# A change to a kernel

A Trainium2 kernel in Tile. Each change is traced through the code before it is run; then its result is given, and at the end why.

## The inputs

From the reference program:

~~~python
D_MODEL = 1024
BATCH = 1
SEQ = 256
DEPTH = 1
N_META = 16
CHUNK = 128
Q_BLOCK = 128
PAD = CHUNK - N_META
D_SSD = 2 * D_MODEL
SSD_HEAD_DIM = 64
H_SSD = D_SSD // SSD_HEAD_DIM
SSD_GROUPS = 4
D_STATE = 128
CONV_K = 4
CONV_DIM = D_SSD + 2 * SSD_GROUPS * D_STATE
H_ATT = 16
ATT_HEAD_DIM = 64
D_ATT = H_ATT * ATT_HEAD_DIM
N_COLS = D_SSD + CONV_DIM + H_SSD + D_ATT + 3 * D_ATT + H_ATT + 2 * D_MODEL
EPS = 1e-6
DEPTH_2 = 2
CONV_CH = 512
N_HEADS = 8
HEAD_DIM = 64
ATTN_CH = N_HEADS * HEAD_DIM
D_MIX = CONV_CH + ATTN_CH
D_IN = 2 * CONV_CH + 3 * ATTN_CH
CONV_K_2 = 31
GRID_W = 64
WIN_R = 8
WIN_C = 16
Q_CB = 16
N_CB = GRID_W // Q_CB
BAND_C = Q_CB + WIN_C
D_FF = 2816
N_EXPERTS = 8
TOP_K = 2
D_FF_EXPERT = 3584
MOE_BLK = 128
N_DENSE = (DEPTH_2 + 1) // 2
N_MOE = DEPTH_2 // 2
D_PLE = 256
LN_EPS = 1e-5
DEEPNORM_ALPHA = (2.0 * DEPTH_2) ** 0.25
DEEPNORM_BETA = (8.0 * DEPTH_2) ** -0.25
_drawn_inputs = setup_inputs
def setup_inputs(seed=0):
    out = dict(first_inputs(seed))
    for name, value in second_inputs(seed + 1).items():
        if name != "x":
            out[name + "_2"] = value
    return out
def setup_inputs(seed=0):
    import zlib
    import numpy as np
    out = dict(_drawn_inputs(seed))
    spreads = {}
    factors = {'b_in_2': 5.729,
     'conv_b_2': 5.953,
     'conv_ln_g_2': 7.331,
     'conv_ln_b_2': 14.11,
     'rpb_2': 64.0,
     'ple_gate_b_2': 25.535,
     'b_out_2': 3.403}
    for name, (base, spread) in spreads.items():
        noise = np.random.default_rng([zlib.crc32(name.encode()), seed]).standard_normal(out[name].shape)
        drawn = base * np.exp(spread * noise) if base else spread * noise
        out[name] = __import__('jax').numpy.asarray(drawn.astype(out[name].dtype))
    for name, factor in factors.items():
        out[name] = (out[name] * factor).astype(out[name].dtype)
    return out
~~~

## The kernel

This version passes the check below. Parts that the changes do not touch are left out, as marked.

~~~python
from contextlib import ExitStack
import numpy as np
import concourse.bass as bass
import concourse.tile as tile
from concourse import mybir
F32 = mybir.dt.float32
F32R = mybir.dt.float32r
BF16 = mybir.dt.bfloat16
I32 = mybir.dt.int32
AF = mybir.ActivationFunctionType
OP = mybir.AluOpType
AX = mybir.AxisListType
PSUM = bass.MemoryType.PSUM
P = 128
D = 1024
# ... lines 16 to 29 left out
NE = 8
FE = 3584
NJ = FE // 512
# ... lines 33 to 48 left out
def _stream1(w_in, w_ps, w_pa, w_out):
# ... lines 50 to 64 left out
    for j in range(4):
        u += _cols(w_in[:, O_G + D + 256 * j:O_G + D + 256 * (j + 1)])
# ... lines 67 to 69 left out
def _stream_mix(w, wo, pw, pg):
    u = _rows(pw, D)
# ... lines 72 to 83 left out
        u += _cols(w1[:, c:c + 256]) + _cols(w3[:, c:c + 256])
    t = np.concatenate([_kt(w2[:, :512]), _kt(w2[:, 512:])], 1)
    return u + [_flat(t[:, k:k + 4]) for k in range(0, 2 * KF, 4)]
def _stream_moe(w1, w3, w2):
    out = np.empty((NE, 6 * NJ, P, UNIT), np.float32)
    for e in range(NE):
        for j in range(NJ):
            c = slice(512 * j, 512 * j + 512)
            out[e, 6 * j:6 * j + 6] = (_rows(w1[e][:, c], 512) + _rows(w3[e][:, c], 512)
                                       + _rows(w2[e][c], 512))
    return out
def _consts():
    i = np.arange(P)
    ident = np.eye(P)
    tri = (i[:, None] <= i[None, :]) * 1.0
    stri = (i[:, None] < i[None, :]) * 1.0
    caus = np.where(i[None, :] > i[:, None], NEG, 0.0)
    sgn = np.where(i < 32, 1.0, -1.0)[:, None]
    iota = np.tile(i[None, :], (P, 1))
    e = np.arange(8)
    less = np.tile(((e[None, :] < e[:, None]) * 1.0).reshape(1, 64), (P, 1))
    return np.concatenate([ident, tri, stri, caus, sgn, iota, less], 1).astype(np.float32)
_, C_TRI, C_STRI, C_CAUS, C_SGN, C_IOTA, C_LESS = 0, 128, 256, 384, 512, 513, 641
N_CONST = 705
def _rpb_index():
    t = np.arange(256)
    r, c = t // 64, t % 64
    dr = r[None, :] - r[:, None] + 7
    dc = np.clip(c[None, :] - c[:, None] + 15, 0, 30)
    lo = np.clip(c - 8, 0, 48)[:, None]
    outside = (c[None, :] < lo) | (c[None, :] >= lo + 16)
    return dr, np.where(outside, 31, dc)
def _per_part(v):
    return np.ascontiguousarray(v.reshape(-1, P).T)
def _host(i):
    g = {k: np.asarray(v) for k, v in i.items()}
    a = {}
    w_in = g["w_in"][0]
    a["x"] = g["x"].reshape(NT, P, D)
    a["meta"] = g["meta_tokens"]
    a["ws"] = np.stack(_stream1(w_in, g["w_proj_ssd"][0], g["w_proj_att"][0], g["w_out"][0]))
    a["wdf"] = _flat(_kt(np.concatenate([w_in[:, O_DT:O_DT + 32], w_in[:, O_F:O_F + 16]], 1)))
    a["consts"] = _consts()
    cw = g["conv_w"][0]
    bdf = np.zeros((P, 1), np.float32)
    bdf[:32, 0] = g["dt_bias"][0]
    bdf[32:48, 0] = g["fgate_bias"][0]
    a["cols1"] = np.concatenate(
        [bdf, _per_part(g["conv_b"][0])] + [_per_part(cw[t]) for t in range(4)]
        + [_per_part(g["gate_bias"][0])], 1)
    a["rows1"] = np.concatenate([g["norm_pre"][0], g["ssd_norm"][0], g["norm_post"][0],
                                 g["a_log"][0], g["d_skip"][0]])[None]
    a["ws2"], a["cols2"], a["rows2"], a["rpb"], a["pT"] = [], [], [], [], []
    dr, dc = _rpb_index()
    for l in range(2):
        a["ws2"] += _stream_mix(g["w_in_2"][l], g["w_out_2"][l], g["ple_w_2"][l], g["ple_gate_w_2"][l])
        if l == 0:
            a["ws2"] += _stream_ffn(g["ffn_w1_2"][0], g["ffn_w3_2"][0], g["ffn_w2_2"][0])
        a["cols2"].append(np.concatenate(
            [_per_part(g["b_in_2"][l])] + [_per_part(g["conv_w_2"][l][t]) for t in range(31)]
            + [_per_part(g[n][l]) for n in ("conv_b_2", "conv_ln_g_2", "conv_ln_b_2")], 1))
        a["rows2"].append(np.stack([g[n][l] for n in ("b_out_2", "ln1_g_2", "ln1_b_2", "ple_gate_b_2",
                                                     "ln2_g_2", "ln2_b_2")]))
        t = np.pad(g["rpb_2"][l], ((0, 0), (0, 0), (0, 1)), constant_values=NEG)[:, dr, dc].reshape(4, 2, NT, P, NT * P)
        a["rpb"].append(t.transpose(0, 3, 1, 2, 4).reshape(4, P, 1024))
        a["pT"].append(_kt(np.ascontiguousarray(g["p_2"][l, 0].T)))
    a["ws2"], a["cols2"], a["rows2"], a["rpb"], a["pT"] = (
        np.stack(a[n]) for n in ("ws2", "cols2", "rows2", "rpb", "pT"))
    a["rows_in"] = np.stack([g["ln_in_g_2"], g["ln_in_b_2"]])
    a["wm"] = _stream_moe(g["moe_w1_2"][0], g["moe_w3_2"][0], g["moe_w2_2"][0])
    a["wr"] = np.concatenate([_flat(_kt(g["w_router_2"][0])), _per_part(g["ln2_g_2"][1]), _per_part(g["ln2_b_2"][1])], 1)
    return a
R_PRE, R_SSD, R_POST, R_AL = 0, 1024, 3072, 4096
def _steps(order):
    return [(e, order[:i].count(e)) for i, e in enumerate(order)]
def _moe_order(steps):
    out = []
    for i in range(len(steps) + 1):
        if i < len(steps):
            out += [(steps[i][0], 6 * steps[i][1] + t) for t in range(4)]
# ... lines 164 to 172 stand in the diff
        self.parts = [[t.rearrange("p (k c) -> p k c", c=width) for t in p] for p in parts]
        self.n = UNIT // width
    def __call__(self, k, c=slice(None)):
        i, k = divmod(k, self.n // len(self.parts))
        return [t[:, k, c] for t in self.parts[i]]
class Kern:
    def __init__(self, tc, ctx, A, nring=(3, 3)):
        self.tc, self.nc, self.A, self.ctx = tc, tc.nc, A, ctx
        nc = self.nc
        self.dram = ctx.enter_context(tc.tile_pool(name="dram", bufs=1, space=bass.MemoryType.DRAM))
        self.const = ctx.enter_context(tc.tile_pool(name="const", bufs=1))
        self.rawp = ctx.enter_context(tc.tile_pool(name="rawp", bufs=nring[0]))
        self.splp = ctx.enter_context(tc.tile_pool(name="splp", bufs=HALVES * nring[1]))
        self.small = ctx.enter_context(tc.tile_pool(name="small", bufs=2))
        self.ps = ctx.enter_context(tc.tile_pool(name="ps", bufs=1, space=PSUM))
        self.hold = ctx.enter_context(ExitStack())
        self.x1 = self.hold.enter_context(tc.tile_pool(name="hold", bufs=1, side="right")).tile([P, NT, D], F32, name="ha")
        self.raws, self.spls = [self.rawp] * nring[0], [self.splp] * (HALVES * nring[1])
        self.ahead, self.ready = 2, []
        self.srcs = [(A["ws"][i],) for i in range(A["ws"].shape[0])]
        self.srcs += [(A["ws2"][i],) for i in range(A["ws2"].shape[0])]
        if "wm" in A:
            self.srcs += [(A["wm"][0, u], e in WIDE) for e, u in _moe_order(STEPS)[:FIXED]]
    def load_ident(self):
        self.cst = self.const.tile([P, N_CONST], F32, name="cst")
        self.nc.scalar.dma_start(self.cst[:, :P], self.A["consts"][:, :P])
        self.ident = self.cst[:, :P]
    def load_consts(self):
        nc, c = self.nc, self.cst
        nc.sync.dma_start(c[:, P:], self.A["consts"][:, P:])
        self.tri = c[:, C_TRI:C_TRI + P]
        self.stri = c[:, C_STRI:C_STRI + P]
        self.sgn = c[:, C_SGN:C_SGN + 1]
        self.ones = self.const.tile([P, P], F32, name="ones")
        nc.gpsimd.memset(self.ones, 1.0)
        self.identb = self.const.tile([P, P], BF16, name="identb")
        nc.vector.tensor_copy(self.identb, self.ident)
        self.nidentb = self.const.tile([P, P], BF16, name="nidentb")
        nc.vector.tensor_scalar(self.nidentb, self.ident, -1.0, None, op0=OP.mult)
        self.causb = self.const.tile([P, P], BF16, name="causb")
        nc.vector.tensor_copy(self.causb, c[:, C_CAUS:C_CAUS + P])
        self.iota = c[:, C_IOTA:C_IOTA + P]
        self.less = c[:, C_LESS:C_LESS + 64].rearrange("p (e j) -> p e j", j=8)
    def bank(self, shape, name):
        return self.ps.tile(shape, F32, name=name, bufs=2 if name == "tp" else 3)
    def prepare(self, src, split=True):
        nc = self.nc
        raw = self.next_of(self.raws).tile([P, UNIT], F32, name="raw")
        nc.sync.dma_start(raw, src)
        out, w = [], UNIT // HALVES
        for i in range(HALVES if split else 0):
            splp = self.next_of(self.spls)
            hi = splp.tile([P, w], F32R, name="whi")
            lo = splp.tile([P, w], F32R, name="wlo")
            x = raw[:, w * i:w * i + w]
            nc.scalar.copy(hi, x)
            nc.vector.tensor_sub(lo, x, hi.bitcast(F32))
            out.append((hi, lo))
        return raw, out
    def next_of(self, pools):
        pools.append(pools.pop(0))
        return pools[-1]
    def rows_unit(self, width):
        while self.srcs and len(self.ready) <= self.ahead:
            self.ready.append(self.prepare(*self.srcs.pop(0)))
        return Unit(*self.ready.pop(0), width)
    def cols_unit(self):
        return self.rows_unit(256)
    def mm3(self, out, lhi, llo, rhi, rlo, start, stop):
        nc = self.nc
        nc.tensor.matmul(out, lhi, rhi, start=start, stop=False)
        nc.tensor.matmul(out, lhi, rlo, start=False, stop=False)
        nc.tensor.matmul(out, llo, rhi, start=False, stop=stop)
    def f_out(self, out, w, c, x, t0, t1):
        n = w.n
        for k in range(n):
            self.mm3(out, *w(k, slice(c, c + P)),
                     x[0][:, k, t0:t1], x[1][:, k, t0:t1], k == 0, k == n - 1)
    def t_out(self, outs, w, k0, x, t0, kall):
        n = w.n
# ... lines 253 to 267 left out
    def rstd(self, v, n=P):
        nc = self.nc
        y, t, p = (self.small.tile([P, 2], F32, name="rs_" + c)[:n, :v.shape[1]] for c in "ytp")
# ... lines 271 to 286 left out
    def row(self, pool, src, off, n, name, bufs=None, eng=None):
# ... lines 288 to 294 left out
    def rms_scale(self, x, n, width, scr, eps):
        nc = self.nc
        ss = self.small.tile([P, 1], F32, name="ss")[:n]
        nc.scalar.activation(scr, x, AF.Square, accum_out=ss)
        v = self.small.tile([P, 1], F32, name="ssv")[:n]
        nc.vector.tensor_scalar(v, ss, 1.0 / width, eps, op0=OP.mult, op1=OP.add)
        return self.rstd(v, n)
    def first_block(self):
        tc, nc, A = self.tc, self.nc, self.A
        with ExitStack() as ctx:
# ... lines 305 to 307 left out
            with tc.tile_pool(name="dts", bufs=1, side="right") as rp:
# ... lines 309 to 314 left out
            with tc.tile_pool(name="ssd", bufs=1, side="right") as sp:
                af = self.x1.rearrange("p a b -> p (a b)").rearrange("p (k t) -> p k t", t=NT * P)
                with tc.tile_pool(name="att", bufs=1) as ap:
# ... lines 318 to 328 left out
                for g in range(4):
# ... lines 330 to 333 left out
                    self.b1_ssd(sp, g, parts.pop(g), zw, y)
            self.rowp = self.hold.enter_context(tc.tile_pool(name="rows", bufs=1, side="right"))
# ... lines 336 to 338 left out
            with tc.tile_pool(name="mrg", bufs=1, side="right") as mp:
# ... lines 340 to 347 left out
    def b1_norm(self, u, others):
        tc, nc, A = self.tc, self.nc, self.A
        with tc.tile_pool(name="nrm", bufs=1, side="right") as pool:
            xs = []
            self.load_ident()
            xm = pool.tile([META, D], F32, name="xm")
            for tb in range(NT):
                x = pool.tile([P, D], F32, name=f"x{tb}")
                nc.sync.dma_start(x, A["x"][tb])
                xs.append((x, P, META + tb * P))
                if tb == 0:
                    g = self.row(pool, A["rows1"], R_PRE, D, "gpre", eng=nc.sync)
                    nc.sync.dma_start(xm, A["meta"])
                    xs.append((xm, META, 0))
            others()
            self.load_consts()
            for x, n, c0 in xs:
                xn = pool.tile([P, D], F32, name="xn", bufs=3)[:n]
                r = self.rms_scale(x, n, D, xn, EPS)
# ... lines 367 to 374 left out
    def b1_dt(self, sc, rp, u, raw, al):
# ... lines 376 to 382 left out
        with tc.tile_pool(name="dt", bufs=1, side="right") as pool:
# ... lines 384 to 409 left out
            for c, (a, b) in enumerate(cks):
# ... lines 411 to 416 left out
        sm = self.bank([P, 8, 32], "sm")
# ... lines 418 to 463 left out
        for src, dst, n, ck in ((nckn, self.rnck, 16, cks),
                                (acs[:, 1:], self.racs, 32, ((0, P), (P, 2 * P)))):
            tp = self.bank([P, TALL], "tp")
            for c, (a, b) in enumerate(ck):
                nc.tensor.transpose(tp[:n, a:b], src[:b - a, c], self.ident[:b - a, :b - a])
            t = rp.tile([32, TALL], F32, name="rows", bufs=2)[:n, :ck[-1][1]]
# ... lines 470 to 475 left out
        nc.scalar.activation(acc, ps, AF.Identity, bias=c[:, 1 + m:2 + m], scale=w[3])
# ... lines 477 to 482 left out
    def b1_xbc(self, sp, g, u):
# ... lines 484 to 498 left out
        for j in range(4):
# ... lines 500 to 505 left out
            xf.append(x)
        xt = sp.tile([P, 3, 512], F32, name="xt", bufs=2)
        for c, (a, b) in enumerate(cks):
# ... lines 509 to 514 left out
    def b1_z(self, sp, g, u):
        nc = self.nc
        zw = sp.tile([P, NT, 512], F32, name="zw", bufs=2)
        zp = [self.bank([P, 512], "acc") for _ in range(NT)]
# ... lines 519 to 580 left out
    def b1_qkv(self, ap, g, u):
# ... lines 582 to 590 left out
        for dst, t0 in ((q, META), (k, 0), (v, 0)):
            w = self.cols_unit()
            for j in range(2):
                acc = self.bank([P, TALL], "acc")[:, t0:]
                self.f_out(acc, w, j * P, u, t0, TALL)
                if dst is q:
# ... lines 597 to 601 left out
        for c, (s0, s1) in enumerate(cks):
# ... lines 603 to 614 left out
    def b1_att(self, ap, g, q, k, vt, z, a):
        nc = self.nc
        last = None
        for hd in range(5):
            if hd < 4:
                new = self.b1_logits(ap, g, hd, q, k)
            if last:
# ... lines 622 to 627 left out
                for tb, L in enumerate(last):
# ... lines 629 to 643 left out
    def b1_logits(self, ap, g, hd, q, k):
# ... lines 645 to 651 left out
        for tb in range(NT):
# ... lines 653 to 657 left out
            mx = self.small.tile([P, 1], F32, name="mx", bufs=4)
            nc.vector.tensor_tensor_reduce(out=L, in0=sp, in1=ck[:, :n], scale=1.0, scalar=3e38,
                                           op0=OP.add, op1=OP.min, accum_out=mx)
            sm = self.small.tile([P, 1], F32, name="smx", bufs=4)
# ... lines 662 to 664 left out
            out.append(L)
        return out
    def b1_merge(self, mp, yp, u, y, af, p1):
# ... lines 668 to 678 left out
        for j in range(4):
            ga = [mp.tile([P, T], F32, name="ga", bufs=4) for _ in range(2)]
# ... lines 681 to 691 left out
        outs = [[self.ps.tile([P, 512], F32, name="sm" if c * tb else "acc", bufs=3) for tb in range(NT)]
                for c in range(2)]
        gp = self.row(yp, A["rows1"], R_POST, D, "ylo", eng=nc.sync)
        xr = yp.tile([P, NT, D], F32, name="p1")
# ... lines 696 to 699 left out
        for some in ([(0, 0)], [(0, 4), (1, 0), (1, 4)]):
# ... lines 701 to 707 left out
        g, b = self.rowk(A["rows_in"], 0), self.rowk(A["rows_in"], D)
        hT = self.transposed()
        with tc.high_priority():
            for tb in range(NT):
                v = self.small.tile([P, 1], F32, name="ssv")
                nc.vector.tensor_add(v, ss[:, tb, 0:1], ss[:, tb, 1:2])
                nc.vector.tensor_scalar(v, v, 1.0 / D, EPS, op0=OP.mult, op1=OP.add)
# ... lines 715 to 722 left out
    def layer_norm(self, x, out, g, b, n=D, eps=LN_EPS):
        nc = self.nc
        k = n // 512
        st = self.small.tile([P, 2, 6], F32, name="lnst")
        for j in range(k):
            nc.vector.bn_stats(st[:, j], x[:, 512 * j:512 * j + 512])
        mv = self.small.tile([P, 2], F32, name="lnmv")
        nc.vector.bn_aggr(mv, st[:, :k].rearrange("p a b -> p (a b)"))
        v = self.small.tile([P, 1], F32, name="lnv")
        nc.vector.tensor_scalar(v, mv[:, 1:2], eps, None, op0=OP.add)
        r = self.rstd(v)
        if g is None:
# ... lines 735 to 747 left out
    def rowk(self, src, off, name="row"):
        return self.row(self.rowp, src, off, D, "row", bufs=2)
    def second_block(self, hT, out):
        tc, nc = self.tc, self.nc
        keep = self.ctx.enter_context(tc.tile_pool(name="keep2", bufs=1))
        h, other = self.x1, keep.tile([P, NT, D], F32, name="hb")
# ... lines 754 to 773 left out
    def ple_prod(self, l):
        phi, plo = self.p
        self.pw = self.hp.tile([P, NT, D], F32, name="pw")
        w = self.rows_unit(D)
# ... lines 778 to 787 left out
        else:
            self.pb = [self.row(self.hp, self.A["rows2"], (6 * l + 3) * D + 512 * c, 512, n)
                       for c, n in enumerate(("pT", "phi"))]
    def transposed(self):
        return tuple(self.hp.tile([P, KD, NT * P], F32R, name=n) for n in ("hhi", "hlo"))
    def mix(self, l, h, hT, h1):
# ... lines 794 to 796 left out
        with ExitStack() as ctx:
# ... lines 798 to 800 left out
            rows = [self.rowk(A["rows2"], (6 * l + j) * D) for j in range(3)]
# ... lines 802 to 827 left out
            def logits(hd):
                Ls.append(self.nb_logits(mp, hd, q, k, A["rpb"][l]))
            for j in range(2):
                for dst, c0 in ((q, 8), (k, 12)):
                    w = self.cols_unit()
                    for e in range(2):
# ... lines 834 to 836 left out
                        if dst is q:
# ... lines 838 to 847 left out
            vp = [self.bank([P, 512], "acc") for _ in range(NT)]
# ... lines 849 to 854 left out
            for hd in range(8):
                if hd + 2 < 8:
                    logits(hd + 2)
                self.nb_out(mp, hd, Ls.pop(0), v, cl, cat)
# ... lines 859 to 869 left out
            for tb in range(NT):
                nc.vector.scalar_tensor_tensor(r[:, tb], h[:, tb], ALPHA, rows[0], op0=OP.mult, op1=OP.add)
# ... lines 872 to 889 left out
            outs = [[self.ps.tile([P, 512], F32, name="sm" if c * tb else "acc", bufs=3) for tb in range(NT)]
                    for c in range(2)]
# ... lines 892 to 895 left out
            with tc.high_priority():
                for tb in range(NT):
# ... lines 898 to 900 left out
                    self.layer_norm(r[:, tb], h1[:, tb], rows[1], rows[2])
                    self.to_f(h1[:, tb], tb, nT)
            return nT
    def nb_logits(self, mp, hd, q, k, rpb):
# ... lines 905 to 911 left out
        for tb in range(NT):
# ... lines 913 to 915 left out
            mx = self.small.tile([P, 1], F32, name="mx", bufs=4)
# ... lines 917 to 919 left out
            sm = self.small.tile([P, 1], F32, name="smx", bufs=4)
# ... lines 921 to 923 left out
            out.append(L)
# ... lines 925 to 945 left out
    def ple(self, h, hT, r, pb):
        nc, A = self.nc, self.A
        with self.tc.tile_pool(name="ple", bufs=2, side="right") as pool:
            for c in range(2):
                outs = [self.bank([P, 512], "acc") for _ in range(NT)]
# ... lines 951 to 960 left out
    def dense(self, l, h, hT, h2):
        tc, nc, A = self.tc, self.nc, self.A
        T = NT * P
        with ExitStack() as ctx:
            fp = ctx.enter_context(tc.tile_pool(name="ffn", bufs=1, side="right"))
            r = h
            pb = self.rowk(A["rows2"], (6 * l + 3) * D)
            self.ple(h, hT, r, [pb[:, :512], pb[:, 512:]])
            g2 = self.rowk(A["rows2"], (6 * l + 4) * D)
            b2 = self.rowk(A["rows2"], (6 * l + 5) * D)
# ... lines 971 to 985 left out
            outs = [[self.ps.tile([P, 512], F32, name="sm" if c * tb else "acc", bufs=3) for tb in range(NT)]
                    for c in range(2)]
            for i, n in ((0, 8), (8, 8), (16, 8), (24, 8), (32, 12)):
                jobs = []
                for j in range(i, i + n, 4):
                    w = self.rows_unit(512)
                    for q in range(4):
                        c, k = divmod(j + q, KF)
                        jobs.append((outs[c], w, [(q, k, k == 0, k == KF - 1)]))
# ... lines 995 to 1004 left out
    def moe(self, l, h, hT, out):
        tc, nc, A = self.tc, self.nc, self.A
        mm = nc.tensor.matmul
        with ExitStack() as ctx:
            raw2 = ctx.enter_context(tc.tile_pool(name="raw2", bufs=2))
            mp = ctx.enter_context(tc.tile_pool(name="moe", bufs=1))
            self.gat = ctx.enter_context(tc.tile_pool(name="gat", bufs=1))
            self.xgs, self.xns, self.ohs = [], [self.gat] * 2, [self.gat] * 2
# ... lines 1013 to 1018 left out
            thi = mp.tile([P, NT, D], F32R, name="thi")
            tlo = mp.tile([P, NT, D], F32R, name="tlo")
# ... lines 1021 to 1058 left out
                for tb in range(NT):
                    nc.scalar.activation(gate[:, tb], lg[:, tb], AF.Exp, bias=mx[:, tb:tb + 1])
                nc.vector.tensor_mul(gate, gate, sel)
                nc.vector.tensor_reduce(gs, gate, axis=AX.X, op=OP.add)
                nc.vector.reciprocal(gs, gs)
                nc.vector.tensor_mul(gate, gate, gs[:, :, None].to_broadcast([P, NT, NE]))
                cnt = rt.tile([P, NE], F32, name="cnt")
                nc.vector.tensor_copy(cnt, pp[:, 2])
                first = {0: [(0, P // 2)]}
                oh = self.one_hot(pos, first)
            iota = self.iota[:, :NE]
            gt = rt.tile([P, NE, NE], F32, name="gt", bufs=2)
            eq = rt.tile([P, NE, NE], F32, name="eq", bufs=2)
            key = rt.tile([P, NE], F32, name="key")
            nc.vector.scalar_tensor_tensor(key, cnt, 8.0, iota, op0=OP.mult, op1=OP.subtract)
            nc.vector.memset(key[:, 0:1], 1e6)
            nc.vector.tensor_tensor(gt, key[:, None, :].to_broadcast([P, NE, NE]),
                                    key[:, :, None].to_broadcast([P, NE, NE]), op=OP.is_gt)
            rank = rt.tile([P, NE], F32, name="rank")
            nc.vector.tensor_reduce(rank, gt, axis=AX.X, op=OP.add)
            perm = rt.tile([P, NE, NE], F32, name="perm")
            nc.vector.tensor_tensor(perm, rank[:, None, :].to_broadcast([P, NE, NE]),
                                    iota[:, :, None].to_broadcast([P, NE, NE]), op=OP.is_equal)
            def choose(dst, src, ind, n):
                nc.vector.tensor_mul(eq[:, :n], ind, src[:, None, :].to_broadcast([P, n, NE]))
                nc.vector.tensor_reduce(dst, eq[:, :n], axis=AX.X, op=OP.add)
            whof = rt.tile([P, NE + 5], F32, name="whof")
            choose(whof[:, :NE], iota, perm, NE)
            caps = rt.tile([P, NE + 1], F32, name="caps")
            nc.vector.memset(caps, 64.0)
            nc.vector.memset(caps[:, 1:2], 192.0)
            nc.vector.memset(caps[:, 2:4], 128.0)
            nc.vector.memset(caps[:, NE:], 192.0)
            ovf = rt.tile([P, NE + 1], F32, name="ovf")
            choose(ovf[:, :NE], cnt, perm, NE)
            nc.vector.tensor_copy(ovf[:, NE:], ovf[:, 0:1])
            nc.vector.tensor_tensor(ovf, ovf, caps, op=OP.is_gt)
            nc.vector.tensor_reduce(whof[:, NE + 4:], ovf, axis=AX.X, op=OP.add)
            order = rt.tile([P, NE + 1], F32, name="order")
            choose(order[:, :NE], ovf[:, :NE], self.less, NE)
            nc.vector.tensor_reduce(order[:, NE:], ovf[:, :NE], axis=AX.X, op=OP.add)
            ind = rt.tile([P, 4, NE + 1], F32, name="ind")
            for i in range(4):
                nc.vector.scalar_tensor_tensor(ind[:, i], order, float(i), ovf, op0=OP.is_equal, op1=OP.mult)
            def overflowing(dst, src):
                some = rt.tile([P, NE + 1], F32, name="some", bufs=2)
                nc.vector.tensor_copy(some[:, :NE], src)
                nc.vector.tensor_copy(some[:, NE:], src[:, 0:1])
                if dst[1] is not None:
                    nc.vector.tensor_sub(some, some, dst[1])
                each = rt.tile([P, 4, NE + 1], F32, name="each", bufs=2)
                nc.vector.tensor_mul(each, ind, some[:, None, :].to_broadcast([P, 4, NE + 1]))
                nc.vector.tensor_reduce(dst[0], each, axis=AX.X, op=OP.add)
            overflowing((whof[:, NE:NE + 4], None), whof[:, :NE])
            who = mp.tile([P, NE + 5], I32, name="who")
            nc.vector.tensor_copy(who, whof)
            posp = mp.tile([P, NT, NE + 5], F32, name="posp")
            gatep = mp.tile([P, NT, NE + 5], F32, name="gatep")
            for tb in range(NT):
                choose(posp[:, tb, :NE], pos[:, tb], perm, NE)
                choose(gatep[:, tb, :NE], gate[:, tb], perm, NE)
                overflowing((posp[:, tb, NE + 1:], caps), posp[:, tb, :NE])
                overflowing((gatep[:, tb, NE + 1:], None), gatep[:, tb, :NE])
            nc.vector.tensor_scalar(posp[:, :, NE:NE + 1], posp[:, :, 1:2], -128.0, None, op0=OP.add)
            nc.vector.tensor_copy(gatep[:, :, NE:NE + 1], gatep[:, :, 1:2])
            r = h
            self.ple(h, hT, r, self.pb)
            self.t = thi, tlo
            first = self.gather(gate, first, oh)
            rctx2.close()
            self.hctx.close()
            self.hold.close()
            raw4 = ctx.enter_context(tc.tile_pool(name="raw4", bufs=1, side="right"))
            self.raws = [raw4] + self.raws
            self.ahead = 3
            self.mp = ctx.enter_context(tc.tile_pool(name="exp", bufs=1, side="right"))
            self.xgs, self.xns, self.ohs = [], [self.gat] * 2, [self.gat] * 2
            def narrow():
                self.raws = [p for p in self.raws if p is not raw3]
            def widen():
                rctx.close()
# ... lines 1140 to 1146 stand in the diff
                          for e, u in _moe_order(STEPS)[FIXED:]]
            a, b = P, P // 2
            fin, stats, gb = [], [], []
            def rows():
                for i in range(2):
                    t = self.ya.tile([P, D], F32, name=f"y{5 + i}")
                    for c in range(2):
                        acc = self.bank([P, 4, P], "acc")
                        for k in range(4):
                            at = KD * i + 4 * c + k
# ... lines 1157 to 1169 stand in the diff
                    some.enter_context(tc.If(n > i))
                    e = nc.sync.value_load(who[0:1, NE + i:NE + i + 1], min_val=0, max_val=NE - 1)
                    steps = _steps((0,) * NJ)
                    self.srcs, self.ready = [(self.wsrc(e, u),) for _, u in _moe_order(steps)], []
                    self.passes(posp, gatep, steps, r, {}, [{0: [(NE + 1 + i, a)]}], done=done)
    def last_norm(self, x, sums, out, st, g, b, dst):
        nc = self.nc
        cc = [slice(512 * i, 512 * i + 512) for i in range(2)]
        xs = []
        for c in range(2):
            xs.append(next(sums))
            for tb in range(NT):
                nc.vector.bn_stats(st[:, tb, c], xs[c][tb])
        mv = self.small.tile([P, NT, 2], F32, name="mv2", bufs=1)
        for tb in range(NT):
            nc.vector.bn_aggr(mv[:, tb], st[:, tb].rearrange("p a b -> p (a b)"))
        v = self.small.tile([P, NT], F32, name="lnv2", bufs=1)
        nc.vector.tensor_scalar(v, mv[:, :, 1], LN_EPS, None, op0=OP.add)
        r = self.rstd(v)
        for tb in range(NT):
            mu, rr = mv[:, tb, 0:1], r[:, tb:tb + 1]
            if tb == 0:
                o = out[tb][:, 768:]
                m = self.small.tile([P, 1], F32, name="lnm")
                nc.vector.scalar_tensor_tensor(m, mu, -1.0, rr, op0=OP.mult, op1=OP.mult)
                nc.scalar.activation(o, xs[1][tb][:, 256:], AF.Identity, scale=rr, bias=m)
                nc.vector.tensor_mul(o, o, g[:, 768:])
                nc.vector.tensor_add(o, o, b[:, 768:])
            for c in range(2):
                n = 512 - 256 * (c > tb)
                s = slice(512 * c, 512 * c + n)
                o = out[tb][:, s]
                nc.vector.scalar_tensor_tensor(o, xs[c][tb][:, :n], mu, g[:, s], op0=OP.subtract, op1=OP.mult)
                nc.vector.scalar_tensor_tensor(o, o, rr, b[:, s], op0=OP.mult, op1=OP.add)
                nc.sync.dma_start(dst[tb][:, cc[c]], out[tb][:, cc[c]])
        for tb in range(NT):
            nc.scalar.copy(x[:, tb, cc[1]], xs[1][tb])
    def wsrc(self, e, u):
        return self.A["wm"][bass.ds(e, 1), u].rearrange("a p c -> (a p) c")
    def one_hot(self, pos, group):
        oh = self.gat.tile([P, NT, 2 * P], F32R, name="oh")
        at = 0
        for e, n in sum(group.values(), []):
            for tb in range(NT):
                self.nc.vector.tensor_scalar(oh[:, tb, at:at + n], self.iota[:, :n], pos[:, tb, e:e + 1], None,
                                             op0=OP.is_equal)
            at += n
        return oh
    def gather(self, gate, group, oh):
        nc = self.nc
        mm = nc.tensor.matmul
        blocks = sum(group.values(), [])
        starts = [sum(n for _, n in blocks[:i]) for i in range(len(blocks) + 1)]
        width = starts[-1]
        gsl = self.gat.tile([P, 3], F32, name="gsl", bufs=2)
        xs = [tuple(self.turn_of(self.xgs, [P, KD, P], "xg") for _ in range(2)) if n == P else
              (self.turn_of(self.xns, [P, KD, 64], "xn", F32),) for _, n in blocks]
        for k in range(0, KD, 2):
            for i, src in enumerate(self.t):
                acc = self.bank([P, 2, 2 * P], "acc")
                for q in range(2):
                    for tb in range(NT):
                        mm(acc[:, q, :width], src[:, tb, (k + q) * P:(k + q + 1) * P], oh[:, tb, :width],
                           start=tb == 0, stop=tb == 1)
                for (_, n), at, x in zip(blocks, starts, xs):
                    src, dst = acc[:, :, at:at + n], x[i if n == P else 0][:, k:k + 2]
                    if n == P or i == 0:
                        nc.scalar.copy(dst, src)
                    else:
                        nc.vector.tensor_add(dst, dst, src)
        gp = self.bank([P, 3], "sm")
        out = []
        for i, ((e, n), at, x) in enumerate(zip(blocks, starts, xs)):
            tp = self.bank([P, NT, P], "tp")
            for tb in range(NT):
                o = oh[:, tb, at:at + n].bitcast(F32)
                for a in range(0, P, n):
                    mm(tp[a:a + n, tb], o, self.ident, start=True, stop=True)
                    mm(gp[a:a + n, i:i + 1], o, gate[:, tb, e:e + 1], start=tb == 0, stop=tb == 1)
            ohT = self.turn_of(self.ohs, [P, NT, P], "ohT")
            nc.scalar.copy(ohT, tp)
            out.append((e, x, ohT, gsl[:, i:i + 1]))
        nc.vector.tensor_copy(gsl[:, :len(blocks)], gp[:, :len(blocks)])
        return {e: [out.pop(0) for _ in b] for e, b in group.items()}
    def turn_of(self, pools, shape, name, dtype=F32R):
        pool = self.next_of(pools)
        return pool.tile(shape, dtype, name=name, bufs=pools.count(pool))
    def passes(self, pos, gate, steps, r, got, groups, aside=(), events={}, done=None):
        todo, left, ys = None, None, {}
        groups = list(groups)
        for i, step in enumerate(steps + [None]):
            new = None
            if i in events:
                events[i]()
            for e, _ in steps[i:i + (3 if i > 5 else 1)]:
                if e not in got:
                    got.update(self.gather(gate, groups[0], self.one_hot(pos, groups.pop(0))))
            if step:
                e, j = step
                new = (e, j, self.hidden([b[1] for b in got[e]]))
            if left:
                self.scatter(left, r)
                left = None
            if not step:
                break
# ... lines 1275 to 1281 stand in the diff
                if j == NJ - 1:
                    left = self.scaled(ys[e], got[e])
            todo = new
        done(self.last_sums(r, todo, ys, got, aside))
    def last_sums(self, r, todo, ys, got, aside):
        nc = self.nc
        e, j, gs = todo
        here = [b[0] in aside for b in got[e]]
        cc = [slice(512 * i, 512 * i + 512) for i in range(2)]
        def scatter(c, parts):
            for tb in range(NT):
                for i, (_, ohT, t) in enumerate(parts):
                    nc.tensor.matmul(outs[tb], ohT[:, tb], t, start=c == 0 and i == 0, stop=i == len(parts) - 1)
                if c == 0:
                    nc.vector.tensor_add(r[:, tb, cc[0]], r[:, tb, cc[0]], outs[tb])
        self.down(ys[e], gs, j, here, (0,))
        outs = [self.bank([P, 512], "acc") for _ in range(NT)]
        parts = self.scaled(ys[e], got[e], (0,))
        self.down(ys[e], gs, j, here, (1,), {1: lambda: scatter(0, parts)})
        yield [r[:, tb, cc[0]] for tb in range(NT)]
        outs = [self.bank([P, 512], n) for n in ("acc", "sm")]
        for tb in range(NT):
            nc.tensor.matmul(outs[tb], self.ident, r[:, tb, cc[1]], start=True, stop=False)
        with self.tc.high_priority():
            parts = self.scaled(ys[e], got[e], (1,))
            scatter(1, parts)
        yield outs
    def hidden(self, xs):
        nc, mp = self.nc, self.mp
        hs = [[], []]
        for i in range(2):
            accs = [self.bank([P, 512], "acc") for _ in xs]
            for k0 in (0, 4):
                w = self.rows_unit(512)
                for x, acc in zip(xs, accs):
                    for k in range(4):
                        self.pair(acc, x, k0 + k, w, k, k0 == 0, k0 + 4 == KD, 4)
            for x, acc in zip(xs, accs):
                if len(x) == 1 or i == 0:
                    t = mp.tile([P, 512], F32, name="eg", bufs=3)
                    nc.scalar.activation(t, acc, AF.Copy if len(x) == 1 else AF.Silu)
                    acc = t
                hs[i].append(acc)
        out = []
        for x, s, t in zip(xs, *hs):
            if len(x) == 2:
                gh = mp.tile([P, 4, P], F32R, name="egs", bufs=4)
                nc.vector.tensor_mul(s, s, t)
                tp = self.bank([P, 4, P], "tp")
                for k in range(4):
                    nc.tensor.transpose(tp[:, k], s[:, k * P:k * P + P], self.ident)
                gl = mp.tile([P, 4, P], F32R, name="egs", bufs=4)
                self.split(gh, gl, tp)
                out.append((gh, gl))
            else:
                sums = []
                for a in (s, t):
                    tp = self.bank([P, 4, P], "tp")
                    for k in range(4):
                        nc.tensor.transpose(tp[:, k], a[:, k * P:k * P + P], self.ident)
                    g = mp.tile([P, 4, 64], F32, name="gd" if not sums else "gt", bufs=2 if sums else 4)
                    nc.vector.tensor_reduce(g, tp.rearrange("p k (h s) -> p k s h", h=2), axis=AX.X, op=OP.add)
                    sums.append(g)
                g = sums[0]
                nc.scalar.activation(g, g, AF.Silu)
                nc.vector.tensor_mul(g, g, sums[1])
                out.append((g,))
        return out
    def pair(self, out, x, kx, w, k, first, last, n):
        if len(x) == 2:
            self.mm3(out, x[0][:, kx], x[1][:, kx], *w(k), first and k == 0, last and k == n - 1)
        else:
            h = 64 * (k % 2)
            self.nc.tensor.matmul(out[h:h + 64], x[0][:, kx], w.raw[:, k], start=first and k < 2,
                                  stop=last and k >= n - 2)
    def down(self, ys, gs, j, aside, halves=(0, 1), between={}):
        nc = self.nc
        outs = [[self.ps.tile([P, 512], F32, name=n, bufs=3) for n in ("acc", "sm")] if a else y
                for y, a in zip(ys, aside)]
        for c in halves:
            w = self.rows_unit(512)
            for y, g, a in zip(outs, gs, aside):
                for k in range(4):
                    self.pair(y[c], g, k, w, k, a or j == 0, a or j == NJ - 1, 4)
                    if k in between:
                        between[k]()
            for y, o, a in zip(ys, outs, aside):
# ... lines 1369 to 1374 left out
    def scaled(self, ys, blocks, halves=(0, 1)):
        nc, mp = self.nc, self.mp
        out = []
        for c in halves:
            for y, (_, _, ohT, gate) in zip(ys, blocks):
# ... lines 1380 to 1385 left out
    def scatter(self, parts, r):
        nc = self.nc
        for c in range(2):
            some = [p for p in parts if p[0] == c]
            for tb in range(NT):
                acc = self.bank([P, 512], "acc")
                for i, (_, ohT, t) in enumerate(some):
# ... lines 1393 to 1399 left out
def kernel(**inputs):
# ... lines 1401 to 1406 left out
    out = nc.dram_tensor("out_0", (NT, P, D), F32, kind="ExternalOutput").ap()
# ... lines 1408 to 1410 left out
    return np.asarray(r.results[0]["out_0"]).reshape(1, NT * P, D)
~~~

## The check

Each version is built for the chip and then run in the instruction-level simulator with its race detector on. The run must end, and the outputs must be finite and agree with the reference within bounds. A version can fail by a data race, a semaphore race, a deadlock, NaN or inf, wrong values, a read of memory that it has not written, or a refusal by the build. The simulator fills memory that was never written with NaN and refuses most reads of bytes that still belong to an earlier tile. Tile gives a tile its slot at its first write; tiles of one tag take their slots in the order in which the code first writes them, while other ready work may be reordered; a deadlock over slots is found when the kernel is built.

## Change 1, to the kernel above

~~~diff
--- before.py
+++ after.py
@@ -164,9 +164,20 @@
         if i:
             out += [(steps[i - 1][0], 6 * steps[i - 1][1] + t) for t in (4, 5)]
     return out
-STEPS = _steps((0, 0, 0, 4, 0, 4, 0, 4, 0, 4, 0, 4, 4, 4) + (1, 5, 6, 7) * NJ + (2,) * NJ + (3,) * NJ)
+def _mixed():
+    small = [e for e in (0, 4, 5, 6, 7) for _ in range(NJ)]
+    out = [small.pop(0) for _ in range(4)]
+    for _ in range(NJ):
+        for e in (1, None, None, None, 2, None):
+            out.append(small.pop(0) if e is None else e)
+    for i in range(NJ):
+        out.append(3)
+        if i % 2 == 0 and small:
+            out.append(small.pop(0))
+    return _steps(out)
+STEPS = _mixed()
 WIDE = (1, 2, 3)
-FIXED = [e for e, _ in _moe_order(STEPS)].index(4)
+FIXED = next(i for i, (e, _) in enumerate(_moe_order(STEPS)) if e)
 class Unit:
     def __init__(self, raw, parts, width):
         self.raw = raw.rearrange("p (k c) -> p k c", c=width)
@@ -1140,7 +1151,7 @@
                 more = ctx.enter_context(tc.tile_pool(name="more", bufs=1, side="right"))
                 self.xgs = [more] * 4
                 self.xns = [more] * 3 + self.xns
-                self.ohs = [more] * 4 + self.ohs
+                self.ohs = [more] * 6 + self.ohs
                 self.ya = more
             es = [nc.sync.value_load(who[0:1, i:i + 1], min_val=0, max_val=NE - 1) for i in range(1, NE)]
             self.srcs += [(A["wm"][0, u] if e == 0 else self.wsrc(es[e - 1], u), e in WIDE)
@@ -1157,13 +1168,14 @@
                             mm(acc[:, k], self.gb[:, at:at + 1].to_broadcast([P, P]), self.ident, start=True, stop=True)
                         nc.scalar.copy(t[:, 512 * c:512 * c + 512], acc.rearrange("p a b -> p (a b)"))
                     gb.append(t)
-                fin.extend(self.ya.tile([P, D], F32, name=n) for n in ("y7", "y8"))
                 stats.append(self.mp.tile([P, NT, 2, 6], F32, name="stats"))
             def done(sums):
+                if not fin:
+                    fin.extend(self.ya.tile([P, D], F32, name=n) for n in ("y7", "y8"))
                 self.last_norm(r, sums, fin, stats[0], *gb, out)
             self.passes(posp, gatep, STEPS, r, first, [
-                {4: [(4, b)]}, {1: [(1, a), (NE, b)], 5: [(5, b)]},
-                {6: [(6, b)], 7: [(7, b)]}, {2: [(2, a)]}, {3: [(3, a)]}], (NE, 4, 5, 6, 7), {2: narrow, 3: widen, len(STEPS) - NJ: rows}, done)
+                {1: [(1, a), (NE, b)], 4: [(4, b)]}, {2: [(2, a)], 5: [(5, b)]},
+                {6: [(6, b)], 7: [(7, b)]}, {3: [(3, a)]}], (NE, 2, 4, 5, 6, 7), {2: narrow, 3: widen, len(STEPS) - 6: rows}, done)
             n = nc.values_load(who[0:1, NE + 4:], min_val=0, max_val=4)
             with ExitStack() as some:
                 for i in range(4):
@@ -1275,7 +1287,7 @@
             if todo:
                 e, j, gs = todo
                 if j == 0:
-                    ys[e] = [self.ya.tile([P, D], F32, name=f"y{7 if b[0] == 4 else b[0]}") if b[0] in aside else
+                    ys[e] = [self.ya.tile([P, D], F32, name="y" + "..6.5757"[b[0]] if b[0] < NE else "y8") if b[0] in aside else
                              [self.bank([P, 512], "sm") for _ in range(2)] for b in got[e]]
                     ys[e] = [[y[:, :512], y[:, 512:]] if b[0] in aside else y for y, b in zip(ys[e], got[e])]
                 self.down(ys[e], gs, j, [b[0] in aside for b in got[e]])
~~~

### Trace

1. Hunks in order.
   - `_mixed()` replaces the `STEPS` tuple: expert order, hence weight stream order and lifetimes of `ys`, `got`, `gsl`.
   - `FIXED` becomes the index of the first non-zero expert.
   - `self.ohs = [more] * 6 + ...`: two more `ohT` slots.
   - `fin` (`y7`, `y8`) moves from `rows` to `done`.
   - `groups`, `aside`, event index: four gathers after the first; expert 2 joins `aside`; `rows` at `len(STEPS) - 6`.
   - The `y` names come from `"..6.5757"`.

2. The schedule by hand, with `NJ` = 3584/512 = 7. `small` holds 35 entries.
   - Steps 0-3: 0,0,0,0.
   - 4-9: 1,0,0,0,2,4.
   - 10-15: 1,4,4,4,2,4.
   - 16-21: 1,4,4,5,2,5.
   - 22-27: 1,5,5,5,2,5.
   - 28-33: 1,5,6,6,2,6.
   - 34-39: 1,6,6,6,2,6.
   - 40-45: 1,7,7,7,2,7.
   - 46-55: 3,7,3,3,7,3,3,7,3,3.
   That is 56 = 8·7 steps. Last steps: 0 at 7, 4 at 18, 5 at 29, 6 at 39, 1 at 40, 2 at 44, 7 at 53, 3 at 55. The final step is expert 3 with j = 6, as `last_sums` needs.

3. `FIXED`: is a runtime expert index needed before `es` exists? `_moe_order` gives hidden units of step 4 as the first non-zero expert, and the slices `[:FIXED]` and `[FIXED:]` meet there. Everything before is expert 0. This closes.

4. Do the groups pop for the right experts? The look-ahead is `steps[i:i + (3 if i > 5 else 1)]`. At i=4 expert 1 pops {1, 4}; at i=6 (steps 6,7,8) expert 2 pops {2, 5}; at i=28 (step 30) expert 6 pops {6, 7}; at i=44 (step 46) expert 3 pops {3}. Widths are 256, 192, 128 and 128, all within `oh`'s 2P columns. `gsl` and `gp` have three columns for at most three blocks. Closed.

5. `y` names: index 2 gives y6, 4 gives y5, 5 gives y7, 6 gives y5, 7 gives y7, and NE gives y8. y5: expert 4 ends at 18, 6 starts at 30. y7: 5 ends at 29, 7 starts at 41. `rows` at i=50 takes y5 and y6, whose users ended at 39 and 44. `done` takes y7 and y8 after 7 ends at 53 and NE at 40. `self.ya` is set by `widen` at i=3, before step 9 first needs it. The extra `ohT` slots cost 2·128·4 = 1024 bytes each, 2 KiB per partition; the total cannot be formed.

6. PSUM tag `sm` has 3 slots (`bufs=2 if name == "tp" else 3`). Experts 0 and 1 are outside `aside`, so each takes two `sm` banks at j = 0. Expert 0's are first written in iteration 1 and last read by `scaled` in iteration 8. Expert 1's are first written in iteration 5 (todo is step 4). Does 2 + 2 > 3 lock up? Expert 1's second bank waits for `scaled(0)`. Steps 5 to 7 of expert 0 add into banks already held and take no new `sm` tile, so reordering might let them pass. Whether the split weight ring allows it is not decided here. This stays a possible fault.

7. Next, `gsl = self.gat.tile([P, 3], F32, name="gsl", bufs=2)`. A tile is held until its last gate reader, in `scaled`. The five tiles that the steps of `STEPS` use are A {0}, B {1, NE, 4}, C {2, 5}, D {6, 7}, E {3}.
   - A and B take the two slots.
   - C, written in the gather at i=6, needs A's slot, which `scaled(0)` in iteration 8 frees.
   - D, from the gather at i=28, needs B or C released. B's last reader is `scaled(1)`: step 40 is todo in iteration 41. C's is `scaled(2)` in iteration 45.
   So the copy `nc.vector.tensor_copy(gsl[:, :len(blocks)], gp[...])` of D cannot run before `scaled` of iteration 41.

8. Is D needed earlier? Expert 6 ends at step 39, so iteration 40 runs `left = self.scaled(ys[e], got[e])` with D's gate, before B's last reader. Can the scheduler carry B's readers ahead? In iteration 41 `self.scatter(left, r)` for expert 6 first writes `acc = self.bank([P, 512], "acc")`. After it, `down` of step 40 first writes new `acc` and `sm` tiles for block NE, because NE is in `aside`: `self.ps.tile([P, 512], F32, name=n, bufs=3) for n in ("acc", "sm")`. First writes of one tag follow code order. So NE's `acc` comes after scatter(6)'s `acc`, which needs expert 6's scaled tile, which needs D, which needs B released, which needs NE's gate read in `scaled` after that `down`. The chain closes on itself.

9. An earlier cycle arises at i=28 through `gp = self.bank([P, 3], "sm")`. Expert 1 holds two `sm` banks from iteration 5 to 41. The gather's `gp` takes the third and keeps it until D's copy runs. Then iteration 28's `down` for step 27 (expert 5, in `aside`) needs an `sm` tile for its c=1 half, and none is free. The NE `sm` tile of iteration 41 is first written after that one by tag order, so `scaled` of iteration 41, which would free B, hence D, hence `gp`, lies behind it. This is again a cycle, met sooner.

10. Does the same count refute the passing order? There, group {6, 7} is gathered at i=14 and needs a slot of {0}, {4} or {1, 5}; {4} ends at step 13 and is scaled within iteration 14, with no tile of a later tag entry in its way. Group {2} is gathered at i=40; expert 1 ends at 38 and 5 at 39, scaled in iterations 39 and 40. Each release falls no later than the iteration of the gather that needs it. In the new order D's wait spans iterations 28 to 41, so the count separates the two versions.

11. Omitted lines of `scaled` could not undo this: the loop header `for y, (_, _, ohT, gate) in zip(ys, blocks)` hands the gate to each block, and `gate` is the slice `gsl[:, i:i+1]`. Other tags: `xg` for expert 3 reuses expert 1's pair after hidden(40), gathered at i=44, which is fine.

12. Ranking: the certain fault is the slot cycle among `gsl` (two slots), `gp`/`sm` (three banks) and B's release. It depends on code order, so every schedule meets it, and it is found while the kernel is built. The possible lock at iteration 5 is of the same kind. The `y` reuse, group widths and indices hold up. The forecast is a deadlock over slots.

Verdict before the run: it deadlocks (chance of passing: 4 in 100).

### Result

The version deadlocked.

~~~text
DeadlockException: Deadlock detected!
Tile gsl_13514 (needed by I-13596, InstTensorCopy from kernel.py::1264) is waiting for a slot of tag 'gsl' (without tag= or offset=, a tile's tag is its name) of pool 'gat' (bufs=2); all of that tag's slots are held by gsl_10910, gsl_11248.
Tile sm_13714 (needed by I-13724, InstMatmult from kernel.py::1367) is waiting for a slot of tag 'sm' (without tag= or offset=, a tile's tag is its name) of pool 'ps' (bufs=3); all of that tag's slots are held by sm_11200, sm_11201, sm_13573.
Tile raw_13902 (needed by I-13903, InstDMACopy from kernel.py::232) is waiting for a slot of tag 'raw' (without tag= or offset=, a tile's tag is its name) of pool 'rawp' (bufs=3); all of that tag's slots are held by raw_13649, raw_13753, raw_13847.
Tile gd_13944 (needed by I-13945, InstTensorReduce from kernel.py::1355) is waiting for a slot of tag 'gd' (without tag= or offset=, a tile's tag is its name) of pool 'exp' (bufs=4); all of that tag's slots are held by gd_13450, gd_13702, gd_13780, gd_13866.
If the tiles on a line above must be live at the same time, raise bufs= for their tag or give some of them another tag.
  line 1420, in kernel: with tile.TileContext(nc) as tc:
~~~

## Trying a fix

Step 9 found it: gsl_13514 is D, held off by B (gsl_10910) and C (gsl_11248). gp (sm_13573) joins sm_11200 and sm_11201, blocking sm_13714. The repair needs a third gsl slot; the mixed order can then stay.

~~~diff
--- before.py
+++ after.py
@@ -1234,5 +1234,5 @@
         starts = [sum(n for _, n in blocks[:i]) for i in range(len(blocks) + 1)]
         width = starts[-1]
-        gsl = self.gat.tile([P, 3], F32, name="gsl", bufs=2)
+        gsl = self.gat.tile([P, 3], F32, name="gsl", bufs=3)
         xs = [tuple(self.turn_of(self.xgs, [P, KD, P], "xg") for _ in range(2)) if n == P else
               (self.turn_of(self.xns, [P, KD, 64], "xn", F32),) for _, n in blocks]
~~~

With three slots B, C and D fit together: A's slot is free after iteration 8, and E takes B's after iteration 41. D's copy then releases gp, so the third sm bank circulates. The failed run had already come past the tight spot at iteration 5. A slot holds 12 bytes of data per partition. The remaining risks are the SBUF total, which already carries 2 KiB for ohT, or a later fault the deadlock hid. Chance of passing: 82 in 100.

The patched version passed the check.

The pass confirms that a third `gsl` slot removes the lock; the patched version was not run on a chip. It cures the fault, adds no order and gives up no part of the mixed schedule, only one slot's space. That the numbered tiles are B, C, D and `gp` is likely, read from creation order; the message gives tags, tile numbers and the waiting lines, but not the groups. The pass shows that a third slot is enough, not that it is the only repair.

## Why change 1 failed

The rule comes from the message and from what is stated of Tile: a slot is granted at a tile's first write, in code order within a tag, and held until the tile's last use, read or write, is done. When all of a tag's slots are held by tiles whose last readers stand behind the waiting write, none of these tiles therefore ever yields its slot. The original step order protected `bufs=2`: a group was finished no later than the iteration of the gather that needed its slot.

On a chip. The build stops while the instructions are being ordered, so no program exists and nothing reaches a chip.

The trace in hindsight. Steps 7 and 9 decided it and hold. Step 5 is false in "before step 9 first needs it": block NE is in `aside`, so step 4, the first of expert 1, needs `self.ya` first, in iteration 5; `widen` at i=3 still precedes it. Step 6's open doubt is settled: the patched version keeps experts 0 and 1 outside `aside` with three `sm` slots, and it builds and passes. Step 8's `acc` cycle was not the one reported, and the same third slot opens it too. Step 11 rested on left-out lines of `scaled`, and step 10's claim that nothing stood in the way was partly a guess.

To carry over. When a change interleaves loops that were run in blocks, recount for each rotating tag how many tiles are live at once, from first write to last reader, including small ones such as a gate column, and which scarce PSUM slot waits with them.
